# A change to a kernel

A Trainium2 kernel in raw Bass. Each change is traced through the code before it is run; then its result is given, and at the end why.

## The inputs

From the reference program:

~~~python
D_MODEL = 1024
BATCH = 1
SEQ = 256
DEPTH = 2
D_MIX = D_MODEL
GLA_WIDTH = D_MODEL // 4
N_GLA_HEADS = 4
GLA_DV = GLA_WIDTH // N_GLA_HEADS
GLA_DK = GLA_DV // 2
GLA_Q = N_GLA_HEADS * GLA_DK
GLA_V = N_GLA_HEADS * GLA_DV
GLA_RANK = 16
GATE_TEMP = 16.0
GLA_CHUNK = 64
DIFF_WIDTH = D_MODEL // 2
DIFF_DQK = 64
N_DIFF_HEADS = DIFF_WIDTH // (2 * DIFF_DQK)
DIFF_DV = 2 * DIFF_DQK
DIFF_QK = N_DIFF_HEADS * 2 * DIFF_DQK
DIFF_V = N_DIFF_HEADS * DIFF_DV
Q_BLOCK = 128
NUM_BUCKETS = 32
MAX_DISTANCE = 128
CONV_CH = D_MODEL // 4
CONV_K = 31
D_FF = 2816
PLE_DIM = 256
NORM_EPS = 1e-6
IN_SPLIT_SIZES = (GLA_Q, GLA_Q, GLA_V, GLA_V, GLA_RANK, GLA_RANK,
                  DIFF_QK, DIFF_QK, DIFF_V, CONV_CH, CONV_CH)
D_IN = GLA_Q * 2 + GLA_V * 2 + GLA_RANK * 2 + DIFF_QK * 2 + DIFF_V + CONV_CH * 2
kernel_name = "hybrid_gla_diffattn_conformer_encoder"
_drawn_inputs = setup_inputs
def setup_inputs(seed: int = 0) -> dict:
    key = jax.random.key(seed)
    ks = iter(jax.random.split(key, 40))
    def nrm(shape, scale):
        return jax.random.normal(next(ks), shape, jnp.float32) * scale
    def gain(shape):
        return 1.0 + 0.1 * jax.random.normal(next(ks), shape, jnp.float32)
    L = DEPTH
    return {
        "x": nrm((BATCH, SEQ, D_MODEL), 1.0),
        "p": nrm((DEPTH, BATCH, SEQ, PLE_DIM), 1.0),
        "ffn1_norm": gain((L, D_MODEL)),
        "ffn1_w_gate": nrm((L, D_MODEL, D_FF), D_MODEL ** -0.5),
        "ffn1_w_up": nrm((L, D_MODEL, D_FF), D_MODEL ** -0.5),
        "ffn1_w_down": nrm((L, D_FF, D_MODEL), D_FF ** -0.5),
        "mix_norm": gain((L, D_MODEL)),
        "w_in": nrm((L, D_MODEL, D_IN), D_MODEL ** -0.5),
        "w_out": nrm((L, D_MIX, D_MODEL), D_MIX ** -0.5),
        "gla_gk_up_f": nrm((L, GLA_RANK, GLA_Q), GLA_RANK ** -0.5),
        "gla_gk_bias_f": nrm((L, GLA_Q), 0.1),
        "gla_gk_up_b": nrm((L, GLA_RANK, GLA_Q), GLA_RANK ** -0.5),
        "gla_gk_bias_b": nrm((L, GLA_Q), 0.1),
        "gla_out_norm": gain((L, GLA_DV)),
        "diff_q_norm": gain((L, DIFF_DQK)),
        "diff_k_norm": gain((L, DIFF_DQK)),
        "diff_lambda": nrm((L, 4, DIFF_DQK), 0.1),
        "diff_out_norm": gain((L, DIFF_DV)),
        "rel_bias": nrm((NUM_BUCKETS, N_DIFF_HEADS, 2), 0.5),
        "conv_dw_w": nrm((L, CONV_K, CONV_CH), CONV_K ** -0.5),
        "conv_dw_b": nrm((L, CONV_CH), 0.02),
        "conv_norm_g": gain((L, CONV_CH)),
        "conv_norm_b": nrm((L, CONV_CH), 0.02),
        "ffn2_norm": gain((L, D_MODEL)),
        "ffn2_w_gate": nrm((L, D_MODEL, D_FF), D_MODEL ** -0.5),
        "ffn2_w_up": nrm((L, D_MODEL, D_FF), D_MODEL ** -0.5),
        "ffn2_w_down": nrm((L, D_FF, D_MODEL), D_FF ** -0.5),
        "ple_norm": gain((L, D_MODEL)),
        "ple_w_gate": nrm((L, D_MODEL, D_MODEL), D_MODEL ** -0.5),
        "ple_w_proj": nrm((L, PLE_DIM, D_MODEL), PLE_DIM ** -0.5),
    }
def setup_inputs(seed=0):
    import zlib
    import numpy as np
    out = dict(_drawn_inputs(seed))
    spreads = {}
    factors = {'gla_gk_bias_f': 6.095,
     'gla_gk_bias_b': 6.301,
     'conv_dw_b': 4.321,
     'conv_norm_b': 7.814,
     'ple_norm': 2.776}
    for name, (base, spread) in spreads.items():
        noise = np.random.default_rng([zlib.crc32(name.encode()), seed]).standard_normal(out[name].shape)
        drawn = base * np.exp(spread * noise) if base else spread * noise
        out[name] = __import__('jax').numpy.asarray(drawn.astype(out[name].dtype))
    for name, factor in factors.items():
        out[name] = (out[name] * factor).astype(out[name].dtype)
    return out
~~~

## The kernel

This version passes the check below. Parts that the changes do not touch are left out, as marked.

~~~python
from contextlib import ExitStack
import numpy as np
import concourse.bass as bass
from concourse import mybir
P = 128
DEPTH, SEQ, D = 2, 256, 1024
D_FF, D_IN, PLE_DIM = 2816, 2848, 256
TOKS = SEQ // P
KD = D // P
HEADS, DK, DV, CHUNK = 4, 32, 64, 64
DIFF_DQK, DIFF_DV = 64, 128
CONV_K, CONV_PAD = 31, 15
BUCKETS, MAX_DISTANCE = 32, 128
EPS = 1e-6
C_Q, C_K, C_V, C_O, C_LOW, C_DQ, C_DK, C_DV, C_CA, C_CG = 0, 128, 256, 512, 768, 800, 1312, 1824, 2336, 2592
# ... lines 16 to 20 left out
M_BM, M_RST, M_TRI, M_N = 0, 256, 768, 1280
# ... lines 22 to 38 left out
def trunk(nc, x, pt, gains, small, consts, masks, rel, w_gate, w_up, w_down, w_in, w_out, ple_gate, ple_proj, out,
# ... lines 40 to 45 left out
    at = [16512]
    def place(name, shape, dt=f32, offset=None):
        n = 4 * int(np.prod(shape[1:]))
        n += -n % 32
        if offset is None:
            offset = at[0]
            at[0] += n
        return nc.alloc_sbuf_tensor_at(name, shape, dt, offset=offset)
# ... lines 54 to 59 left out
    a1_at = at[0]
# ... lines 61 to 63 left out
    XS = place("XS", [P, TOKS, 512])
    ACC = XS
    SQ = place("SQ", [P, TOKS, 512])
    h_at = at[0]
    H = place("H", [P, 3, TOKS, 256])
    SG = place("SG", [P, TOKS, 256])
    GB = place("GB", [P, D])
    PT = place("PT", [P, 2, SEQ])
    PTS = [place(f"PT{s}", [P, 2, SEQ], f32r) for s in ("hi", "lo")]
    SM = place("SM", [P, S_N])
    CN = place("CN", [P, K_N])
    CM = place("CM", [P, M_N])
    wb_at = at[0]
    WB = place("WB", [P, 8, WIN])
    U = place("U", [P, 2, SEQ + 2 * CONV_PAD])
    STAT = place("STAT", [P, 128])
    assert at[0] <= 229344, at[0]
    PJ = place("PJ", [P, TOKS, D_IN], offset=ht_at)
    g_at = ht_at + 4 * TOKS * D_IN
    QK = place("QK", [P, 2, SEQ], offset=g_at)
    B = place("B", [P, 2, SEQ], offset=g_at + 2048)
    GA = place("GA", [P, 2, SEQ], offset=g_at + 2 * 2048)
    EP = place("EP", [P, 2, SEQ], offset=g_at + 3 * 2048)
    EN = place("EN", [P, 2, SEQ], offset=g_at + 4 * 2048)
    KET = place("KET", [P, 4, P], offset=g_at + 5 * 2048)
    LOW = place("LOW", [32, SEQ], offset=g_at + 6 * 2048)
    ST = place("ST", [P, 2, 3, 256], offset=g_at + 6 * 2048 + 1024)
    TG = place("TG", [P, 2, 256], offset=g_at + 6 * 2048 + 1024 + 6144)
    assert g_at + 6 * 2048 + 1024 + 6144 + 2048 <= ht_at + 2 * 4 * (D_FF // P) * SEQ
    VR = place("VR", [P, SEQ], offset=g_at + 4 * 2048)[:]
    AS = [place(f"AS{h}", [P, 512], offset=a0_at + 2048 * h) for h in range(4)]
    YC = place("YC", [P, 2, SEQ], offset=a0_at + 8192)
    DIAG = [place("DIAG0", [P, 2 * TAPS_PE[0], P], offset=g_at), place("DIAG1", [P, 2 * TAPS_PE[1], P], offset=a0_at + 10240)]
# ... lines 97 to 103 stand in the diff
    ident = CN[:, K_ID:K_ID + P]
    SS = STAT[:, 0:4]
    MS = STAT[:, 4:6]
    RS = STAT[:, 6:8]
    TT = STAT[:, 8:16]
    DC = STAT[:, 16:24]
    QS = STAT[:, 24:40]
    KS = STAT[:, 40:56]
    MX = STAT[:, 56:60]
    NX = STAT[:, 60:64]
    SUMS = STAT[:, 64:80]
    RC = STAT[:, 80:96]
    CF = STAT[:, 96:98]
    NLAM = STAT[:, 98:99]
    LE = STAT[:, 99:101]
    YS = STAT[:, 104:112]
    ZS = STAT[:, 112:120]
    LD = STAT[:, 120:122]
    bank = [nc.alloc_psum_tensor(f"bank{i}", [P, 512], f32) for i in range(8)]
    with ExitStack() as ctx:
        class Signal:
            def __init__(self, name, per_layer, primed=0):
                self.sem = ctx.enter_context(nc.semaphore(name))
                self.per_layer, self.primed = per_layer, primed
            def at(self, layer, n):
                return layer * self.per_layer + (self.primed + n)
        passed = {e: ctx.enter_context(nc.semaphore(f"passed_{e}")) for e in ("sp", "pool", "dve")}
        raw_ready = [Signal(f"raw_ready{i}", 32 * (UNITS // RING)) for i in range(RING)]
        hi_ready = Signal("hi_ready", UNITS)
        lo_ready = Signal("lo_ready", UNITS, RING)
        w_used = Signal("w_used", UNITS, RING)
        x_loaded = ctx.enter_context(nc.semaphore("x_loaded"))
        x_rest_loaded = ctx.enter_context(nc.semaphore("x_rest_loaded"))
# ... lines 137 to 157 left out
        silu_ready = Signal("silu_ready", 2 * 2 * CHUNKS)
        h_ready = Signal("h_ready", 2 * 2 * CHUNKS, 6)
        act_step = Signal("act_step", act_steps)
        dve_step = Signal("dve_step", dve_steps)
        proj_ready = Signal("proj_ready", 12)
        cg_tanh = Signal("cg_tanh", 2)
        conv_u = Signal("conv_u", 2)
        conv_uT = Signal("conv_uT", 1)
        conv_in = Signal("conv_in", 1)
        conv_step = Signal("conv_step", 2 * sum(TAPS_AT) + 1)
        diag_ready = Signal("diag_ready", 2)
        conv_pe = Signal("conv_pe", 1)
        ln_mean = Signal("ln_mean", 1)
        ln_centred = Signal("ln_centred", 1)
        ln_sq = Signal("ln_sq", 1)
        ln_var = Signal("ln_var", 1)
        ln_sd = Signal("ln_sd", 1)
        ln_rstd = Signal("ln_rstd", 1)
        ln_y = Signal("ln_y", 1)
        conv_tanh = Signal("conv_tanh", 1)
        conv_act = Signal("conv_act", 1)
        conv_hi = Signal("conv_hi", 1)
        conv_lo = Signal("conv_lo", 1)
        qk_T = Signal("qk_T", 1)
        qk_ready = Signal("qk_ready", 1)
        low_T = Signal("low_T", 1)
        low_ready = Signal("low_ready", 1)
        z_psum = Signal("z_psum", 1)
        z_abs = Signal("z_abs", 1)
        z_min = Signal("z_min", 1)
        z_log = Signal("z_log", 1)
        b_ready = Signal("b_ready", 1)
# ... lines 190 to 198 stand in the diff
        gla_a = Signal("gla_a", 4)
        ds_psum = Signal("ds_psum", 4)
        ds_read = Signal("ds_read", 4)
        st_ready = Signal("st_ready", 1)
        gla_o = Signal("gla_o", 2)
        gla_sq = Signal("gla_sq", 2)
        gla_ms = Signal("gla_ms", 1)
        gla_sd = Signal("gla_sd", 1)
        gla_y = Signal("gla_y", 1)
        dqk_sq = Signal("dqk_sq", 2)
        dqk_ms = Signal("dqk_ms", 2)
        dqk_sd = Signal("dqk_sd", 2)
        dqk_n = Signal("dqk_n", 2)
        dqk_T = Signal("dqk_T", 4)
        dqk_ready = Signal("dqk_ready", 4)
        lam_d = Signal("lam_d", 1)
        lam_e = Signal("lam_e", 1)
        sc_psum = Signal("sc_psum", 4)
        sc_biased = Signal("sc_biased", 4)
        p_ready = Signal("p_ready", 4)
        w_ready = Signal("w_ready", 4)
        wT_psum = Signal("wT_psum", 4)
        wT_ready = Signal("wT_ready", 4)
        o_psum = Signal("o_psum", 4)
        o_scaled = Signal("o_scaled", 1)
        o_sq = Signal("o_sq", 1)
        o_ms = Signal("o_ms", 1)
        o_sd = Signal("o_sd", 1)
        o_y = Signal("o_y", 1)
        pt_hi = Signal("pt_hi", 1)
        pt_lo = Signal("pt_lo", 1)
        pg_tanh = Signal("pg_tanh", 4)
        pg_mul = Signal("pg_mul", 4)
        wg_v = w_gate.rearrange("j l (k p) n -> (j l) p k n", p=P)
        wu_v = w_up.rearrange("j l (k p) n -> (j l) p k n", p=P)
        wd_v = w_down.rearrange("j l (k p) n -> j l p k n", p=P)
        win_v = w_in.rearrange("l (k p) n -> l p k n", p=P)
        wout_v = w_out.rearrange("l (k p) n -> l p k n", p=P)
        pg_v = ple_gate.rearrange("l (k p) n -> l p k n", p=P)
        pp_v = ple_proj.rearrange("l (k p) n -> l p k n", p=P)
        OUT_K = ((0, 1, 6, 7), (2, 3, 4, 5))
        unit_words = {}
        for f in (0, 1):
            for c in range(2 * CHUNKS):
                unit_words[U_FFN[f] + c] = 2048
            for d in range(14):
                unit_words[U_FFN[f] + 22 + d] = 512 * DOWN[d % 7]
        for g, (_, n) in enumerate(GROUPS):
            unit_words[U_IN + 2 * g] = unit_words[U_IN + 2 * g + 1] = 4 * n
        for u in (*range(U_OUT, U_OUT + 4), *range(U_PP, UNITS + 2)):
            unit_words[u] = 2048
        PAIR = [(0, 1), (2, 3), (6, 7)]
        G_PAIR = [PAIR[1], PAIR[0]]
        def xhalf(half):
            return slice(512 * half, 512 * half + 512)
        def n_gu(f, c):
            return f * (CHUNKS + 2 + 8) + c
        N_DOWN = (CHUNKS, 2 * CHUNKS + 10)
        N_IN, N_OUT = CHUNKS + 2, CHUNKS + 8
        N_PG = 2 * CHUNKS + 12
        ENDS = {1: [(N_DOWN[0] + h, U_FFN[0] + 22 + 7 * h + 6) for h in (0, 1)],
                2: [(N_OUT + h, U_OUT + 2 + h) for h in (0, 1)],
                3: [(N_DOWN[1] + h, U_FFN[1] + 22 + 7 * h + 6) for h in (0, 1)],
                4: [(N_PG + h, U_PG + 2 * h + 1) for h in (0, 1)]}
        ACC_PAIR = {1: (PAIR[2], PAIR[0]), 2: (PAIR[0], PAIR[1]), 3: (PAIR[2], PAIR[1]), 4: (PAIR[1], PAIR[1])}
        PP_PAIR = (PAIR[0], PAIR[2])
        def product_done(layer, n_first, last_unit, tok):
            if tok == 0:
                return gemm_tok0.sem, gemm_tok0.at(layer, n_first + 1)
            return w_used.sem, w_used.at(layer, last_unit + 1)
        block = ctx.enter_context(nc.Block())
        @block.sync
        def _(sp):
            sp.dma_start(CN[:], consts).then_inc(const_loaded, 16)
            sp.dma_start(X[:, :, xhalf(0)], x[:, :, xhalf(0)]).then_inc(x_loaded, 16)
            layer = 0
            def load(us, i, pieces):
                sp.wait_ge(lo_ready.sem, lo_ready.at(layer, 6 * i + (us + 1 - RING)))
                sp.sem_inc(passed["sp"], 1)
                for dst, src in pieces:
                    sp.dma_start(dst, src).then_inc(raw_ready[us % RING].sem, 16)
            def slot(us, k, n):
                return raw[us % RING][:, 0:k * n].rearrange("p (k n) -> p k n", k=k)
            def chunk(cs, i, u0, row):
                n0 = 768 * i + 256 * cs
                for kh in (0, 1):
# ... lines 285 to 289 left out
            with sp.Fori(0, DEPTH) as layer:
                def ffn(f):
# ... lines 292 to 298 left out
                    for half in (0, 1):
                        k0 = 0
                        for d, n in enumerate(DOWN):
# ... lines 302 to 307 left out
                for g, (c0, n) in enumerate(GROUPS):
# ... lines 309 to 313 left out
                for kh in (0, 1):
                    for half in (0, 1):
                        u = U_OUT + 2 * kh + half
                        s = slot(u, 4, 512)
                        load(u, 0, [(s[:, 2 * j:2 * j + 2],
                                     wout_v[layer, :, OUT_K[kh][2 * j]:OUT_K[kh][2 * j] + 2, xhalf(half)])
                                    for j in (0, 1)])
                ffn(1)
                s = slot(U_PP, 2, 1024)
                load(U_PP, 0, [(s[:, j:j + 1], pp_v[layer, :, j:j + 1, :]) for j in (0, 1)])
                for half in (0, 1):
                    for kh in (0, 1):
                        u = U_PG + 2 * half + kh
                        s = slot(u, 4, 512)
                        load(u, 0, [(s[:, 2 * j:2 * j + 2], pg_v[layer, :, 4 * kh + 2 * j:4 * kh + 2 * j + 2, xhalf(half)])
                                    for j in (0, 1)])
                chunk(0, 0, UNITS, layer + 1)
            for half in (0, 1):
                for tok in (0, 1):
                    sp.wait_ge(x_half.sem, x_half.at(DEPTH - 1, 12 + 2 * half + tok + 1))
                    sp.dma_start(out[:, tok, xhalf(half)], X[:, tok, xhalf(half)]).then_inc(y_stored, 16)
            sp.wait_ge(y_stored, 64)
        @block.gpsimd
        def _(pool):
            pool.dma_start(ON[:], rel).then_inc(once_loaded, 16)
            pool.dma_start(GB[:], gains[0:1, :].partition_broadcast(P)).then_inc(gain_ready.sem, 16)
            pool.wait_ge(rt_copied, 1)
            pool.wait_ge(hi_ready.sem, 20)
            pool.dma_start(scratch.ap(), RT[:].unsqueeze(1).to_broadcast([8, P, 512])).then_inc(rel_stored, 16)
            pool.wait_ge(rel_stored, 16)
            pool.dma_start(WB[:], bass.AP(scratch, P - 1, [[511, P], [512 * P, 8], [1, WIN]])).then_inc(rel_loaded, 16)
            pool.dma_start(CM[:], masks).then_inc(masks_loaded, 16)
            with pool.Fori(0, DEPTH) as layer:
# ... lines 347 to 368 stand in the diff
                            nc.gpsimd.memset(AS[h][:], 0.0).then_inc(as_zero.sem, 1)
        @block.scalar
        def _(act):
            one, eps = CN[:, K_ONE1:K_ONE1 + 1], CN[:, K_EPS:K_EPS + 1]
            act.wait_ge(const_loaded, 16)
            act.wait_ge(rel_psum, 1)
            nc.scalar.activation(RT[:], bank[0][0:8, :], ACT.Copy).then_inc(rt_copied, 1)
            layer = 0
            chain = [0]
            def link(ins):
                chain[0] += 1
                ins.then_inc(act_step.sem, 1)
                act.wait_ge(act_step.sem, act_step.at(layer, chain[0]))
            def split(u, i=0):
                act.wait_ge(w_used.sem, w_used.at(layer, 6 * i + (u + 1 - RING)))
                act.wait_ge(raw_ready[u % RING].sem, raw_ready[u % RING].at(layer, 64 * i + 32 * (u // RING + 1)))
                n = unit_words[u]
                nc.scalar.activation(whi[u % RING][:, 0:n], raw[u % RING][:, 0:n], ACT.Copy).then_inc(hi_ready.sem, 1)
            def fill_hi(dst, n, b, gain=1.0):
                act.wait_ge(tp_full.sem, tp_full.at(layer, n + 1))
                src = bank[b][:]
                if len(dst.shape) == 3:
                    src = src.rearrange("p (k t) -> p k t", k=dst.shape[1])
                nc.scalar.activation(dst, src, ACT.Copy, scale=gain).then_inc(tp_hi.sem, 1)
            def norm_fill(q, j, A):
                half, tok = j // 2, j % 2
                fill_hi(A[0][:, 4 * half:4 * half + 4, P * tok:P * tok + P], F_NORM[q] + j, 4 + tok)
            def square(q, half, tok):
                act.wait_ge(x_half.sem, x_half.at(layer, 4 * q - 4 + (2 * half + tok + 1) if q else 0))
                if q:
                    act.wait_ge(rstd_ready.sem, rstd_ready.at(layer, q))
                if 4 * q + 2 * half + tok >= 2:
                    act.wait_ge(sq_done.sem, sq_done.at(layer, 4 * q + 2 * half + tok - 1))
# ... lines 402 to 407 left out
            with act.Fori(0, DEPTH) as layer:
# ... lines 409 to 457 left out
                def evacuate(g):
                    c0, n = GROUPS[g]
                    for tok in (0, 1):
# ... lines 461 to 463 left out
                        nc.scalar.activation(PJ[:, tok, c0:c0 + n], bank[G_PAIR[g % 2][tok]][:, 0:n], ACT.Copy,
                                             scale=RS[:, tok:tok + 1]).then_inc(proj_ready.sem, 1)
                def square_qk(i, c0):
                    for tok in (0, 1):
                        act.wait_ge(proj_ready.sem, proj_ready.at(layer, 2 * (1 + i) + tok + 1))
                        if i:
                            act.wait_ge(dqk_ms.sem, dqk_ms.at(layer, 1))
                        ins = nc.scalar.activation(SQ[:, tok, :], PJ[:, tok, c0:c0 + 512], ACT.Square)
# ... lines 472 to 503 left out
                for tok in (0, 1):
                    act.wait_ge(proj_ready.sem, proj_ready.at(layer, tok + 1))
                    nc.scalar.activation(PJ[:, tok, C_CG:C_CG + 256], PJ[:, tok, C_CG:C_CG + 256], ACT.Tanh,
# ... lines 507 to 526 left out
                for tok in (0, 1):
                    act.wait_ge(proj_ready.sem, proj_ready.at(layer, 6 + tok + 1))
                    nc.scalar.activation(TG[:, tok, :], PJ[:, tok, C_O:C_O + 256], ACT.Tanh,
# ... lines 530 to 561 left out
                nc.scalar.activation(KET[:].rearrange("p a b -> p (a b)"), bank[4][:], ACT.Copy).then_inc(ket_ready.sem, 1)
# ... lines 563 to 591 left out
                for t in (0, 1):
                    ins = nc.scalar.activation(SQ[:, t, :], PJ[:, t, C_DQ:C_DQ + 512], ACT.Square)
# ... lines 594 to 631 left out
        def _(dve):
# ... lines 633 to 650 left out
            def fill_lo(hi, lo, n, b, gain=None):
# ... lines 652 to 657 left out
                else:
                    ins = nc.vector.scalar_tensor_tensor(lo, src, gain, hi.bitcast(f32), ALU.mult, ALU.subtract)
# ... lines 660 to 664 left out
            def update(q, half, tok):
# ... lines 666 to 668 left out
                nc.vector.scalar_tensor_tensor(xv, bank[ACC_PAIR[q][half][tok]][:], 1.0 if q == 2 else 0.5, xv,
                                               ALU.mult, ALU.add).then_inc(x_half.sem, 1)
            def scaled(q, half, tok):
# ... lines 672 to 676 left out
                nc.vector.tensor_tensor(XS[:, tok, :], X[:, tok, xhalf(half)], GB[:, xhalf(half)],
                                        ALU.mult).then_inc(xs_ready.sem, 1)
# ... lines 679 to 684 left out
            with dve.Fori(0, DEPTH) as layer:
                def head(q, A, u):
# ... lines 687 to 700 left out
                    nc.vector.tensor_scalar(MS, MS, 1 / D, EPS, ALU.mult, ALU.add).then_inc(ms_ready.sem, 1)
                def head_rstd(q):
# ... lines 703 to 705 left out
                    else:
                        link(nc.vector.reciprocal(RS, MS))
                        nc.vector.tensor_scalar(RS, RS, 0.5, None, ALU.mult).then_inc(rstd_ready.sem, 1)
                def hidden(f, c, i=0):
                    for tok in (0, 1):
                        dve.wait_ge(silu_ready.sem, silu_ready.at(layer, 6 * i + (2 * (f * CHUNKS + c) + tok + 1)))
                        nc.vector.scalar_tensor_tensor(H[:, c % 3, tok, :], bank[PAIR[c % 3][tok]][:, 256:512],
                                                       RS[:, tok:tok + 1], SG[:, tok, :],
                                                       ALU.mult, ALU.mult).then_inc(h_ready.sem, 1)
# ... lines 715 to 747 left out
                def conv(n):
                    for tap in range(taps[0], taps[0] + n):
                        for ct in (0, 1):
# ... lines 751 to 753 left out
                            if tap == 0:
                                ins = nc.vector.tensor_scalar(acc, src, w, SM[:, S_CB + ct:S_CB + ct + 1], ALU.mult, ALU.add)
                            else:
                                dve.wait_ge(conv_step.sem, conv_step.at(layer, 2 * tap + ct - 1))
                                ins = nc.vector.scalar_tensor_tensor(acc, src, w, acc, ALU.mult, ALU.add)
                            ins.then_inc(conv_step.sem, 1)
                    taps[0] += n
                def ms_qk(i):
# ... lines 762 to 764 left out
                    nc.vector.tensor_scalar(S_, S_, 1 / DIFF_DQK, EPS, ALU.mult, ALU.add).then_inc(dqk_ms.sem, 1)
                def norm_qk(i, c0):
# ... lines 767 to 769 left out
                    for tok in (0, 1):
                        v = PJ[:, tok, c0:c0 + 512].rearrange("p (g d) -> p g d", d=DIFF_DQK)
                        r = S_[:, 8 * tok:8 * tok + 8].unsqueeze(2).to_broadcast([P, 8, DIFF_DQK])
                        ins = nc.vector.tensor_tensor(v, v, r, ALU.mult)
# ... lines 774 to 777 left out
                for j in (0, 1):
                    o = S_LP + 128 * j
                    ins = nc.vector.tensor_tensor_reduce(out=TG[:, j, 0:64], in0=SM[:, o:o + 64], in1=SM[:, o + 64:o + 128],
                                                         scale=1.0, scalar=0.0, op0=ALU.mult, op1=ALU.add,
                                                         accum_out=LD[:, j:j + 1])
                ins.then_inc(lam_d.sem, 1)
                nc.vector.tensor_scalar(SM[:, S_GQ:S_GQ + 1], SM[:, S_GQ:S_GQ + 1], DIFF_DQK ** -0.5, None, ALU.mult)
                nc.vector.tensor_scalar(SM[:, S_GGLA:S_GGLA + 1], SM[:, S_GGLA:S_GGLA + 1], 0.5, None, ALU.mult)
                link(nc.vector.tensor_tensor(SM[:, S_GDIFF:S_GDIFF + 1], SM[:, S_GDIFF:S_GDIFF + 1],
                                             SM[:, S_ONE_LAM:S_ONE_LAM + 1], ALU.mult))
                split(39)
                def masked(h):
                    dve.wait_ge(gla_sc.sem, gla_sc.at(layer, h + 1))
                    dve.wait_ge(as_zero.sem, as_zero.at(layer, h + 1))
                    dve.sem_inc(passed["dve"], 1)
                    nc.vector.copy_predicated(AS[h][:], CM[:, M_TRI:M_TRI + 512].bitcast(u32),
                                              bank[(2, 3, 0, 1)[h]][:]).then_inc(gla_a.sem, 1)
                def biased(h):
# ... lines 796 to 800 left out
                    dve.sem_inc(passed["dve"], 1)
# ... lines 802 to 809 left out
                    nc.vector.tensor_scalar(NX, MX, -1.0, None, ALU.mult).then_inc(sc_biased.sem, 1)
                def combine(h):
# ... lines 812 to 814 left out
                    link(nc.vector.scalar_tensor_tensor(CF, SUMS[:, 4 * h:4 * h + 2], NLAM, r[:, 2:4], ALU.mult, ALU.mult))
                    for t in (0, 1):
                        ins = nc.vector.scalar_tensor_tensor(SP[:, h % 2, t, :], SP[:, h % 2, 2 + t, :], CF[:, t:t + 1],
                                                             SP[:, h % 2, t, :], ALU.mult, ALU.add)
                    ins.then_inc(w_ready.sem, 1)
                bm = CM[:, M_BM:M_BM + 256]
                bm2 = bm.unsqueeze(1).to_broadcast([P, 2, 256])
                def b2(b):
                    return bank[b][:].rearrange("p (a e) -> p a e", a=2)
                split(40)
                for tok in (0, 1):
                    dve.wait_ge(cg_tanh.sem, cg_tanh.at(layer, tok + 1))
                    a = PJ[:, tok, C_CA:C_CA + 256]
                    nc.vector.scalar_tensor_tensor(a, PJ[:, tok, C_CG:C_CG + 256], 1.0, a, ALU.add,
                                                   ALU.mult).then_inc(conv_u.sem, 1)
# ... lines 830 to 845 left out
                for tok in (0, 1):
                    dve.wait_ge(go_tanh.sem, go_tanh.at(layer, tok + 1))
                    a = PJ[:, tok, C_O:C_O + 256]
                    ins = nc.vector.scalar_tensor_tensor(a, TG[:, tok, :], 1.0, a, ALU.add, ALU.mult)
# ... lines 850 to 858 left out
                dve.wait_ge(rel_loaded, 16)
                biased(0)
                dve.wait_ge(z_min.sem, z_min.at(layer, 1))
                dve.wait_ge(z_log.sem, z_log.at(layer, 1))
                bb, ga = B[:].rearrange("p a b -> p (a b)"), GA[:].rearrange("p a b -> p (a b)")
                link(nc.vector.tensor_tensor(ga, bb, ga, ALU.subtract))
                dve.wait_ge(masks_loaded, 16)
                link(nc.vector.tensor_tensor_scan(bb, CM[:, M_RST:M_RST + 512], ga, 0.0, ALU.mult, ALU.add))
                link(nc.vector.tensor_copy(TT, bb.rearrange("p (n c) -> p n c", c=CHUNK)[:, :, CHUNK - 1]))
                tb = TT.unsqueeze(2).to_broadcast([P, 8, CHUNK])
                b3, g3 = (v.rearrange("p (n c) -> p n c", c=CHUNK) for v in (bb, ga))
                link(nc.vector.tensor_tensor(g3[:, 4:8], g3[:, 4:8], tb[:, 4:8], ALU.add))
                link(nc.vector.tensor_tensor(b3[:, 4:8], g3[:, 4:8], b3[:, 4:8], ALU.subtract))
                nc.vector.tensor_tensor(g3, tb, b3, ALU.subtract).then_inc(b_ready.sem, 1)
                dve.wait_ge(lam_e.sem, lam_e.at(layer, 1))
                link(nc.vector.tensor_tensor(NLAM, LE[:, 1:2], LE[:, 0:1], ALU.subtract))
                link(nc.vector.tensor_tensor(NLAM, NLAM, SM[:, S_LAM:S_LAM + 1], ALU.subtract))
                combine(0)
                biased(1)
                dve.wait_ge(qk_ready.sem, qk_ready.at(layer, 1))
                dve.wait_ge(e_ready.sem, e_ready.at(layer, 1))
                q2 = QK[:, 0:1, :].to_broadcast([P, 2, SEQ])
                k2 = QK[:, 1:2, :].to_broadcast([P, 2, SEQ])
                nc.vector.tensor_tensor(GA[:], k2, GA[:], ALU.mult)
                nc.vector.scalar_tensor_tensor(EP[:], q2, DK ** -0.5, EP[:], ALU.mult, ALU.mult)
                nc.vector.tensor_tensor(EN[:], k2, EN[:], ALU.mult).then_inc(gated_ready.sem, 1)
                conv(TAPS_AT[7])
                split(48)
                combine(1)
                biased(2)
                conv(TAPS_AT[8])
                for h in range(4):
                    masked(h)
                biased(3)
                combine(2)
                dve.wait_ge(ds_psum.sem, ds_psum.at(layer, 1))
                nc.vector.tensor_tensor(ST[:, 0, 0:2, :], b2(2), bm2, ALU.mult).then_inc(ds_read.sem, 1)
                dve.wait_ge(ds_psum.sem, ds_psum.at(layer, 2))
                nc.vector.tensor_tensor(ST[:, 0, 2, :], bank[3][:, 0:256], bm, ALU.mult).then_inc(ds_read.sem, 1)
                dve.wait_ge(ds_psum.sem, ds_psum.at(layer, 3))
                nc.vector.tensor_tensor(ST[:, 1, 0, :], bank[0][:, 256:512], bm, ALU.mult).then_inc(ds_read.sem, 1)
                dve.wait_ge(ds_psum.sem, ds_psum.at(layer, 4))
                nc.vector.tensor_tensor(ST[:, 1, 1:3, :], b2(1), bm2, ALU.mult).then_inc(ds_read.sem, 1)
                dve.wait_ge(ds_read.sem, ds_read.at(layer, 4))
                for dst, src, n in ((1, 0, 1), (2, 1, 2)):
                    nc.vector.scalar_tensor_tensor(ST[:, 0, dst, :], ST[:, 0, src, :], DC[:, n:n + 1], ST[:, 0, dst, :],
                                                   ALU.mult, ALU.add)
                    nb = 3 - n
                    ins = nc.vector.scalar_tensor_tensor(ST[:, 1, 2 - dst, :], ST[:, 1, 2 - src, :],
                                                         DC[:, 4 + nb:5 + nb], ST[:, 1, 2 - dst, :], ALU.mult, ALU.add)
                    if dst == 1:
                        link(ins)
                ins.then_inc(st_ready.sem, 1)
                conv(TAPS_AT[9])
                combine(3)
                dve.wait_ge(conv_pe.sem, conv_pe.at(layer, 1))
                dve.wait_ge(conv_step.sem, conv_step.at(layer, 2 * sum(TAPS_AT)))
                nc.vector.tensor_tensor(ACC[:, 0, :], ACC[:, 0, :], bank[4][:], ALU.add).then_inc(conv_step.sem, 1)
                dve.wait_ge(ln_mean.sem, ln_mean.at(layer, 1))
                a2 = ACC[:, 0, :].rearrange("p (c t) -> p c t", c=2)
                nc.vector.tensor_tensor(a2, a2, bank[4][:, 0:SEQ].unsqueeze(1).to_broadcast([P, 2, SEQ]),
                                        ALU.subtract).then_inc(ln_centred.sem, 1)
                split(49)
                dve.wait_ge(gla_sq.sem, gla_sq.at(layer, 2))
                link(nc.vector.tensor_reduce(YS.rearrange("p (t h) -> p t h", t=2),
                                             SQ[:, 1, :].rearrange("p (t h e) -> p t h e", t=2, h=4), AX.X, ALU.add))
                nc.vector.tensor_scalar(YS, YS, 1 / DV, EPS, ALU.mult, ALU.add).then_inc(gla_ms.sem, 1)
                for t in (0, 1):
                    go = PJ[:, t, C_O:C_O + 256]
                    ins = nc.vector.tensor_tensor(PJ[:, t, 0:256], bank[2 + t][:, 0:256], go, ALU.mult)
                link(ins)
                dve.wait_ge(gla_sd.sem, gla_sd.at(layer, 1))
                link(nc.vector.reciprocal(YS, YS))
                for t in (0, 1):
                    v = PJ[:, t, 0:256].rearrange("p (h e) -> p h e", h=4)
                    ins = nc.vector.tensor_tensor(v, v, YS[:, 4 * t:4 * t + 4].unsqueeze(2).to_broadcast([P, 4, DV]), ALU.mult)
                ins.then_inc(gla_y.sem, 1)
                dve.wait_ge(ln_sd.sem, ln_sd.at(layer, 1))
                nc.vector.reciprocal(VR, VR).then_inc(ln_rstd.sem, 1)
                dve.wait_ge(ln_rstd.sem, ln_rstd.at(layer, 1))
                nc.vector.tensor_tensor(a2, a2, VR.unsqueeze(1).to_broadcast([P, 2, SEQ]),
                                        ALU.mult).then_inc(ln_y.sem, 1)
# ... lines 941 to 944 left out
                for t in (0, 1):
                    v = PJ[:, t, C_DQ:C_DQ + 512].rearrange("p (h e) -> p h e", h=4)
                    ins = nc.vector.tensor_tensor(v, bank[6 + t][:].rearrange("p (h e) -> p h e", h=4),
                                                  rc[:, :, 0, t:t + 1].to_broadcast([P, 4, DIFF_DV]), ALU.mult)
# ... lines 949 to 951 left out
                link(nc.vector.scalar_tensor_tensor(yc, ACC[:, 0, :], 1.0, yc, ALU.add, ALU.mult))
                nc.vector.tensor_scalar(yc, yc, 0.5, None, ALU.mult).then_inc(conv_act.sem, 1)
                dve.wait_ge(o_sq.sem, o_sq.at(layer, 1))
                link(nc.vector.tensor_reduce(ZS, SQ[:].rearrange("p t (h e) -> p (t h) e", e=DIFF_DV), AX.X, ALU.add))
                nc.vector.tensor_scalar(ZS, ZS, 1 / DIFF_DV, EPS, ALU.mult, ALU.add).then_inc(o_ms.sem, 1)
# ... lines 957 to 962 left out
                for t in (0, 1):
                    v = PJ[:, t, C_DQ:C_DQ + 512].rearrange("p (h e) -> p h e", h=4)
                    ins = nc.vector.tensor_tensor(v, v, ZS[:, 4 * t:4 * t + 4].unsqueeze(2).to_broadcast([P, 4, DIFF_DV]),
                                                  ALU.mult)
                ins.then_inc(o_y.sem, 1)
                split(50)
                for i, b in enumerate((5, 6)):
# ... lines 970 to 985 left out
                for half in (0, 1):
                    if half == 0:
                        split(92)
                    for tok in (0, 1):
# ... lines 990 to 992 left out
                        nc.vector.scalar_tensor_tensor(SQ[:, tok, :], SQ[:, tok, :], 1.0, bank[PP_PAIR[half][tok]][:],
                                                       ALU.add, ALU.mult).then_inc(pg_mul.sem, 1)
                        dve.wait_ge(pg_mul.sem, pg_mul.at(layer, 2 * half + tok + 1))
                        xv = X[:, tok, xhalf(half)]
                        nc.vector.scalar_tensor_tensor(xv, SQ[:, tok, :], 0.5, xv, ALU.mult, ALU.add).then_inc(x_half.sem, 1)
# ... lines 998 to 1006 left out
        def _(pe):
# ... lines 1008 to 1013 left out
            def product(out, a, k, tok, slot, j, n, n_cols, first, last, col=0):
                t = slice(P * tok, P * tok + P)
                c = slice(n * j + col, n * j + col + n_cols)
                nc.tensor.matmul(out, a[0][:, k, t], whi[slot][:, c], start=first, stop=False)
                nc.tensor.matmul(out, a[0][:, k, t], wlo[slot][:, c], start=False, stop=False)
                return nc.tensor.matmul(out, a[1][:, k, t], whi[slot][:, c], start=False, stop=last)
            def unit_tok0(u, a, ks, pair, first, last, n=512, i=0):
                pe.wait_ge(lo_ready.sem, lo_ready.at(layer, 6 * i + (u + 1)))
                for j, k in enumerate(ks):
                    ins = product(bank[pair[0]][:, 0:n], a, k, 0, u % RING, j, n, n,
                                  first and j == 0, last and j == len(ks) - 1)
                if last:
                    ins.then_inc(gemm_tok0.sem, 1)
            def unit_tok1(u, a, ks, pair, first, last, n=512):
                for j, k in enumerate(ks):
                    ins = product(bank[pair[1]][:, 0:n], a, k, 1, u % RING, j, n, n,
                                  first and j == 0, last and j == len(ks) - 1)
# ... lines 1031 to 1034 left out
            def fill(n, b, blocks, waited):
                pe.wait_ge(tp_lo.sem, tp_lo.at(layer, n - waited))
                for j, src in enumerate(blocks):
# ... lines 1038 to 1045 left out
            with pe.Fori(0, DEPTH) as layer:
# ... lines 1047 to 1052 left out
                def ffn(f):
# ... lines 1054 to 1072 left out
                    for half in (0, 1):
                        k0 = 0
                        pair = ACC_PAIR[q + 1][half]
                        for d, n in enumerate(DOWN):
# ... lines 1077 to 1090 left out
                def group(g):
# ... lines 1092 to 1098 left out
                    if g >= 2:
                        pe.wait_ge(proj_ready.sem, proj_ready.at(layer, 2 * (g - 2) + 2))
# ... lines 1101 to 1107 left out
                def transposes(b, blocks, signal, rows=P):
                    for j, src in enumerate(blocks):
                        ins = nc.tensor.transpose(bank[b][0:rows, P * j:P * j + P], src, ident)
                    ins.then_inc(signal.sem, 1)
                def proj_unit(u):
                    g, kh = (u - U_IN) // 2, (u - U_IN) % 2
                    pe.wait_ge(proj_ready.sem, proj_ready.at(layer, 2 * (g - 2) + 2))
                    n, pair = GROUPS[g][1], G_PAIR[g % 2]
                    unit(u, A0, range(4 * kh, 4 * kh + 4), pair, kh == 0, kh == 1, n)
                def diff_scores(h):
                    if h:
                        pe.wait_ge(sc_biased.sem, sc_biased.at(layer, h))
                    for t in (0, 1):
                        for m in (0, 1):
                            r = slice(64 * m, 64 * m + 64)
# ... lines 1123 to 1125 left out
                def gla_scores(h):
                    r = slice(DK * h, DK * h + DK)
                    for d in (0, 1):
                        for tok in (0, 1):
                            o = P * (2 * d + tok)
                            t = slice(P * tok, P * tok + P)
# ... lines 1132 to 1141 left out
                def values(h):
                    pe.wait_ge(wT_ready.sem, wT_ready.at(layer, h + 1))
                    for t in (0, 1):
                        for kt in (0, 1):
                            ins = nc.tensor.matmul(bank[6 + t][:, DIFF_DV * h:DIFF_DV * h + DIFF_DV],
                                                   WT[h % 2][:, P * (2 * kt + t):P * (2 * kt + t) + P],
                                                   PJ[:, kt, C_DV + DIFF_DV * h:C_DV + DIFF_DV * h + DIFF_DV],
# ... lines 1149 to 1165 left out
                transposes(6, [PJ[:, tok, C_CA + P * ct:C_CA + P * ct + P] for ct in (0, 1) for tok in (0, 1)], conv_uT)
# ... lines 1167 to 1169 left out
                for i in (0, 1):
                    transposes(4 + i, [PJ[:, tok, C_DQ + 256 * i + P * h:C_DQ + 256 * i + P * h + P]
                                       for h in (0, 1) for tok in (0, 1)], dqk_T)
                group(3)
                proj_unit(U_IN + 8)
                pe.wait_ge(dqk_n.sem, dqk_n.at(layer, 2))
                pe.wait_ge(conv_in.sem, conv_in.at(layer, 1))
                for i in (0, 1):
                    transposes(6 + i, [PJ[:, tok, C_DK + 256 * i + P * h:C_DK + 256 * i + P * h + P]
                                       for h in (0, 1) for tok in (0, 1)], dqk_T)
                pe.wait_ge(proj_ready.sem, proj_ready.at(layer, 8))
                pe.wait_ge(dqk_ready.sem, dqk_ready.at(layer, 2))
                transposes(4, [PJ[:, tok, C_LOW:C_LOW + 32] for tok in (0, 1)], low_T, 32)
                proj_unit(U_IN + 9)
                pe.wait_ge(low_ready.sem, low_ready.at(layer, 1))
                pe.wait_ge(small_ready.sem, small_ready.at(layer, 16))
                for d in (0, 1):
                    ins = nc.tensor.matmul(bank[5][:, SEQ * d:SEQ * d + SEQ], SM[0:32, S_UP + P * d:S_UP + P * d + P],
                                           LOW[:], start=True, stop=True)
                ins.then_inc(z_psum.sem, 1)
                pe.wait_ge(dqk_ready.sem, dqk_ready.at(layer, 4))
                diff_scores(0)
                proj_unit(U_IN + 10)
                pe.wait_ge(proj_ready.sem, proj_ready.at(layer, 10))
                transposes(4, [PJ[:, tok, c:c + P] for c in (C_Q, C_K) for tok in (0, 1)], qk_T)
                diff_scores(1)
                proj_unit(U_IN + 11)
                diff_scores(2)
                transpose_w(0)
                pe.wait_ge(gated_ready.sem, gated_ready.at(layer, 1))
                transposes(4, [GA[:, d, P * tok:P * tok + P] for d in (0, 1) for tok in (0, 1)], ket_T)
                for h in range(4):
                    if h == 2:
                        pe.wait_ge(proj_ready.sem, proj_ready.at(layer, 12))
# ... lines 1204 to 1215 stand in the diff
                pe.wait_ge(st_ready.sem, st_ready.at(layer, 1))
                for tok in (0, 1):
                    o = bank[2 + tok]
                    for d in (0, 1):
                        for h in range(4):
                            nc.tensor.matmul(o[:, DV * h:DV * h + DV], AS[h][:, P * (2 * d + tok):P * (2 * d + tok) + P],
                                             PJ[:, tok, C_V + DV * h:C_V + DV * h + DV],
                                             start=d == 0 and h == 0, stop=False, skip_group_check=True)
                    for par in (0, 1):
                        n = 2 * tok + par
                        r = slice(64 * par, 64 * par + 64)
                        for d, s in ((0, n - 1), (1, n)):
                            if 0 <= s <= 2:
                                ins = nc.tensor.matmul(o[r, 0:256], EP[:, d, CHUNK * n:CHUNK * n + CHUNK], ST[:, d, s, :],
                                                       start=False, stop=True, skip_group_check=True)
                    ins.then_inc(gla_o.sem, 1)
                    if tok == 0:
                        pe.wait_ge(conv_step.sem, conv_step.at(layer, 2 * sum(TAPS_AT) + 1))
                        for ct in (0, 1):
                            ins = nc.tensor.matmul(bank[4][:, 0:SEQ], ones, ACC[:, 0, SEQ * ct:SEQ * ct + SEQ],
                                                   start=ct == 0, stop=ct == 1)
                        ins.then_inc(ln_mean.sem, 1)
                pe.wait_ge(ln_sq.sem, ln_sq.at(layer, 1))
                for ct in (0, 1):
                    ins = nc.tensor.matmul(bank[4][:, SEQ:2 * SEQ], ones, SQ[:, 0, SEQ * ct:SEQ * ct + SEQ],
                                           start=ct == 0, stop=ct == 1)
                ins.then_inc(ln_var.sem, 1)
                pe.wait_ge(sc_biased.sem, sc_biased.at(layer, 4))
                values(0)
                transpose_w(2)
                values(1)
                pe.wait_ge(gla_y.sem, gla_y.at(layer, 1))
                pe.wait_ge(ln_sd.sem, ln_sd.at(layer, 1))
                fill(F_Y, 4, [PJ[:, tok, P * k:P * k + P] for k in (0, 1) for tok in (0, 1)], 0)
# ... lines 1250 to 1271 left out
                for i, b in enumerate((5, 6)):
                    fill(F_Y + 1 + i, b, [PJ[:, tok, C_DQ + P * (2 * i + h):C_DQ + P * (2 * i + h) + P]
# ... lines 1274 to 1312 left out
def kernel(x, p, ffn1_norm, ffn1_w_gate, ffn1_w_up, ffn1_w_down, mix_norm, w_in, w_out,
# ... lines 1314 to 1340 left out
    m[:, M_RST:M_RST + 512] = (np.arange(512) % CHUNK != 0)[None, :]
    same = i[:, None] // CHUNK == i[None, :] // CHUNK
# ... lines 1343 to 1372 left out
~~~

## The check

Each version is built for the chip and then run in the instruction-level simulator with its race detector on. The run must end, and the outputs must be finite and agree with the reference within bounds. A version can fail by a data race, a semaphore race, a deadlock, NaN or inf, wrong values, a read of memory that it has not written, or a refusal by the build. The simulator fills memory that was never written with NaN and refuses most reads of bytes that still belong to an earlier tile.

## Change 1, to the kernel above

~~~diff
--- before.py
+++ after.py
@@ -97,7 +97,6 @@
     assert TAPS_PE[0] <= 6 and TAPS_PE[1] <= 6 and sum(TAPS_AT) + sum(TAPS_PE) == CONV_K
     QT, KT = (place(n, [P, 4, SEQ], offset=a1_at + 8192 * i) for i, n in enumerate(("QT", "KT")))
     WT = [place(f"WT{i}", [P, 512], offset=a1_at + 8192 * i + 4096) for i in (0, 1)]
-    V2 = [place(f"V2_{t}", [P, 2, 256], offset=a1_at + 8192 * t + 6144) for t in (0, 1)]
     SP = place("SP", [P, 2, 4, SEQ], offset=h_at)
     ON = place("ON", [BUCKETS, I_N], offset=wb_at)
     RT = place("RT", [8, 512], offset=wb_at + 4096)
@@ -190,9 +189,7 @@
         e_ready = Signal("e_ready", 1)
         gated_ready = Signal("gated_ready", 1)
         go_tanh = Signal("go_tanh", 2)
-        v2_zero = Signal("v2_zero", 1)
         as_zero = Signal("as_zero", 4)
-        v2_ready = Signal("v2_ready", 1)
         ket_T = Signal("ket_T", 1)
         ket_ready = Signal("ket_ready", 1)
         gla_sc = Signal("gla_sc", 4)
@@ -347,22 +344,10 @@
                 pool.wait_ge(x_half.sem, x_half.at(layer, 0))
                 pool.dma_start(SM[:], small[layer]).then_inc(small_ready.sem, 16)
                 pool.dma_start(PT[:], pt[layer]).then_inc(pt_ready.sem, 16)
-                for t in (0, 1):
-                    last = nc.gpsimd.memset(V2[t][:], 0.0)
-                last.then_inc(v2_zero.sem, 1)
                 for q in (1, 2, 3, 4):
                     pool.wait_ge(xs_ready.sem, xs_ready.at(layer, 4 * q))
                     pool.dma_start(GB[:], gains[bass.ds(4 * layer + q, 1), :].partition_broadcast(P)).then_inc(gain_ready.sem, 16)
                     if q == 1:
-                        pool.wait_ge(proj_ready.sem, proj_ready.at(layer, 10))
-                        pool.wait_ge(v2_zero.sem, v2_zero.at(layer, 1))
-                        pool.sem_inc(passed["pool"], 1)
-                        for t in (0, 1):
-                            for par in (0, 1):
-                                r = slice(64 * par, 64 * par + 64)
-                                last = nc.gpsimd.tensor_copy(V2[t][r, par, :], PJ[r, t, C_V:C_V + 256])
-                        last.then_inc(v2_ready.sem, 1)
-                        pool.wait_ge(v2_ready.sem, v2_ready.at(layer, 1))
                         pool.wait_ge(w_used.sem, w_used.at(layer, U_OUT))
                         pool.sem_inc(passed["pool"], 1)
                         for h in range(4):
@@ -1204,12 +1189,14 @@
                     gla_scores(h)
                 transpose_w(1)
                 diff_scores(3)
-                pe.wait_ge(v2_ready.sem, v2_ready.at(layer, 1))
                 pe.wait_ge(ket_ready.sem, ket_ready.at(layer, 1))
                 for i in range(4):
                     pe.wait_ge(gla_a.sem, gla_a.at(layer, i + 1))
-                    nc.tensor.matmul(bank[(2, 3, 0, 1)[i]][:], KET[:, i, :], V2[i % 2][:].rearrange("p a b -> p (a b)"),
-                                     start=True, stop=True).then_inc(ds_psum.sem, 1)
+                    for par in ((0, 1), (0,), (1,), (0, 1))[i]:
+                        r = slice(CHUNK * par, CHUNK * par + CHUNK)
+                        ins = nc.tensor.matmul(bank[(2, 3, 0, 1)[i]][:, 256 * par:256 * par + 256], KET[r, i, :],
+                                               PJ[r, i % 2, C_V:C_V + 256], start=True, stop=True)
+                    ins.then_inc(ds_psum.sem, 1)
                 conv_taps(0)
                 conv_taps(1)
                 ones = CN[:, K_ONE:K_ONE + P]
~~~

### Trace

1. The diff, hunk by hunk.
 - Placement: drops `V2`, two [P,2,256] buffers at `a1_at + 8192 * t + 6144`.
 - Signals: drops `v2_zero` and `v2_ready`.
 - Pool: drops the two memsets of `V2`, the waits on `proj_ready` 10 and `v2_zero`, one `sem_inc(passed["pool"], 1)`, four copies PJ to `V2`, and the self-wait on `v2_ready`.
 - PE: drops the wait on `v2_ready`. The single K=128, N=512 matmul per `i` becomes one or two K=64, N=256 matmuls from `KET[r, i, :]` and `PJ[r, i % 2, C_V:C_V + 256]` into halves of banks 2, 3, 0, 1. `ds_psum` rises once per `i`.

2. Space and names. `V2` had an explicit `offset`, and `place` advances `at[0]` only when `offset is None`, so no later address moves. Its bytes, 6144 to 8191 of each A1 half, lie after QT/KT (4096 bytes) and WT (2048 bytes). No printed line after the change names `V2`, `v2_zero` or `v2_ready`.

3. Do the new products compute the same sums? Formerly `V2[t][r, par, :]` held V on rows 64*par to 64*par+63 and zero on the other 64 rows. Column block `par` of the old product was therefore the sum over those 64 rows alone. The new call gives the operands [64,128] and [64,256], with an output of [128,256] at column 256*par. With `KET` filled from `for d in (0, 1) for tok in (0, 1)`, block i is d = i//2, tok = i%2, which agrees with `PJ[r, i % 2, ...]`. The contraction is equal; only additions of zero have gone.

4. Are the halves that are no longer written ever read?
 - i=0: par 0 and 1 write bank 2, columns 0:512. DVE reads `b2(2)`, all 512.
 - i=1: par 0 writes bank 3, 0:256. DVE reads `bank[3][:, 0:256]`.
 - i=2: r is 64:128, par 1 writes bank 0, 256:512. DVE reads `bank[0][:, 256:512]`.
 - i=3: both halves of bank 1 are written. DVE reads `b2(1)`.
 
 Each read range equals the written range. The ST slots are S0, S1 of tok 0 and S2 of tok 1 forward, then S1 of tok 0 and S2, S3 of tok 1 backward, unchanged. The stale scores in bank 3, 256:512 and bank 0, 0:256 have no printed reader in this stage.

5. Accumulate bits. For i=0 the par=1 matmul carries `start=True` on bank 2, where par=0 has just written. The Trainium skill's PSUM page says such a first matmul clears the written-bits over the whole 2 KiB bank on its quadrants, and not the data. Does anything accumulate onto par 0 afterwards? No: each half is one complete matmul with `start=True, stop=True`. The data survives for DVE. The later output product on banks 2 and 3 opens with `start=d == 0 and h == 0`, which clears the bank again; h = 1, 2, 3 then overwrite their disjoint columns and d=1 adds. Nothing is lost.

6. Operand legality. `KET` and `PJ` are both f32 by `place`'s default, in SBUF. Each pair of operands starts at the same partition, 0 or 64, with 64 rows. Output starts at partition 0, has 128 partitions, and 256 fp32 columns stay inside one bank. Row bases other than 0 are already in `gla_scores`, which has `r = slice(DK * h, DK * h + DK)`.

7. Who orders PJ's V columns before PE's read? The removed pool copy waited on `proj_ready` 10, and PE got the order through `v2_ready`. PE itself now must have it. Before the qk transposes PE runs `pe.wait_ge(proj_ready.sem, proj_ready.at(layer, 10))`, and inside the score loop at h == 2 it waits for 12, all six groups times two tokens. Both lines precede the new matmuls in PE's program. ACT's evacuation of every PJ column, rows of both chunks, is then complete. The value 12*layer+12 cannot be met by an earlier layer's increments, as `per_layer` is 12.

8. KET and the banks. `ket_ready` is still waited on, and ACT wrote all 512 columns of KET in one activation. For i = 0, 1, 2, 3 `gla_a` 1 to 4 covers DVE's masked read of banks 2, 3, 0, 1 before each is overwritten. PE's own earlier scores in those banks precede that read.

9. Completion. `ins.then_inc(ds_psum.sem, 1)` is on the last matmul only: par 1 for i=0 and i=3. DVE then reads the par 0 half as well. The skill's TensorE page says matmuls complete in program order and that one increment on the last tile is sound, row tiles included. Counts are 1, 2, 3, 4 per layer against `per_layer` 4, and DVE waits for 1 to 4.

10. Two row tiles in one bank. For i=0, rows 0:64 write bank 2 columns 0:256 and rows 64:128 write bank 2 columns 256:512, back to back with no wait between; i=3 does so in bank 1. Does this collide? The skill's PSUM page warns that TensorE writes from different row tiles into one bank and quadrant at the same time raise a collision on the chip. That is a genuine hardware hazard here. `gla_scores` gives no counterexample, since h appears to go with its own bank; the bank lines of `diff_scores` are left out. Whether the simulator overlaps row tiles, or reports two writes of the same in-order engine to disjoint columns, is not shown. As a byte-level race between engines there is none. This remains the open risk.

11. Pool after the removal. The q=1 branch is now `wait_ge(w_used.sem, w_used.at(layer, U_OUT))`, then the sem_inc, then the AS memsets. Does AS, over A0, lose an order? U_OUT units used means PE has finished all reads of A0 for the input projection, and those products needed both hi and lo fills, so their writers are done. The former `proj_ready` 10 added no reader of A0. The `as_zero` counts stay 1 to 4.

12. Other waits on the removed chain. `passed["pool"]` rises once fewer per layer, and no printed line waits on it. GB's DMAs have `xs_ready` before them, PT and SM have `x_half`. The removal only takes away waits, so no cycle can be added: PE's new products need `gla_a` from DVE, which needs `gla_sc` and `as_zero`, both earlier than these matmuls.

13. Reuse of PJ. PE reads V again in the output product after these matmuls, so whatever guarded V's next overwrite on that read guards the new, earlier one too. DVE's later write `PJ[:, t, 0:256]` covers Q and K columns, while V is 256:512.

14. Weighing. Values, halves, bits, counts and order all hold. The riskiest new access is PE's direct read of PJ's V, closed by `proj_ready.at(layer, 10)` and 12 on PE. The one fault candidate is the pair of row tiles in banks 2 and 1, a possible bank conflict that would be reported as B. With disjoint columns on one in-order engine, the more likely forecast is a pass.

Verdict before the run: it passes the check (chance of passing: 75 in 100).

### Result

The version failed with a data race.

~~~text
PsumBankConflict: PSUM bank conflict (core 0): PE WRITE(bank2) and the earlier PE WRITE(bank2) both use PSUM bank 2, partitions 0-31, and nothing orders them: the earlier instruction is PE instruction #1231 and engine PE is only synchronized with PE instructions through #1210. PSUM collision: two Tensor Engine matmuls from different row tiles (stationary operands at SBUF partitions 0 and 64, tiling mode 64x128) write the same PSUM bank quadrant (partitions 0-127 and 0-127) without ordering. The PE array runs different row tiles of one tiling mode concurrently; on trn2 this is NRT error 1004 (PSUM_COLLISION) at 4 or more fp32 columns per matmul and silently wrong sums at 1-2 columns.
Prior Instruction I-4813 :  PE Matmult wait:S[gla_a]>=R[PE_tmp_4728] out=[dt.float32@bank2_set:[[512, 128], [1, 256]]] in=[dt.float32@PJ_79_set+256:[[5696, 64], [1, 256]], dt.float32@KET_85_set:[[512, 64], [1, 128]]] start_tensor_calc=True stop_tensor_calc=True tile_size=(64, 128) tile_position=(0, 0) 
Current Instruction I-4814 :  PE Matmult out=[dt.float32@bank2_set+256:[[512, 128], [1, 256]]] in=[dt.float32@PJ_79_set+364800:[[5696, 64], [1, 256]], dt.float32@KET_85_set+32768:[[512, 64], [1, 128]]] start_tensor_calc=True stop_tensor_calc=True tile_size=(64, 128) tile_position=(64, 0)  update:S[ds_psum]++1
~~~

## Trying a fix

Step 10 found this: instructions I-4813 and I-4814 are the `i=0` pair, from `KET` partitions 0 and 64, both writing `bank2`. Only I-4814 raises `ds_psum`. The `i=3` pair repeats the slip in bank 1. Each par 1 product needs a wait on its par 0 product's completion.

~~~diff
--- before.py
+++ after.py
@@ -195,4 +195,5 @@
         gla_sc = Signal("gla_sc", 4)
         gla_a = Signal("gla_a", 4)
+        ds_half = Signal("ds_half", 2)
         ds_psum = Signal("ds_psum", 4)
         ds_read = Signal("ds_read", 4)
@@ -1197,4 +1198,7 @@
                         ins = nc.tensor.matmul(bank[(2, 3, 0, 1)[i]][:, 256 * par:256 * par + 256], KET[r, i, :],
                                                PJ[r, i % 2, C_V:C_V + 256], start=True, stop=True)
+                        if par == 0 and i in (0, 3):
+                            ins.then_inc(ds_half.sem, 1)
+                            pe.wait_ge(ds_half.sem, ds_half.at(layer, 1 + i // 3))
                     ins.then_inc(ds_psum.sem, 1)
                 conv_taps(0)
~~~

The par 1 product in banks 2 and 1 now starts only after its par 0 product completes. `ds_half` rises twice per layer and is waited on at 1 and 2, so its count closes. `ds_psum` still rises four times. The added semaphore replaces two removed ones. PE waits on its own earlier instruction, so no cycle forms. The remaining risk is an order that the removed pool copies gave to some left-out line; the printed waits show none. Chance of passing: 90 in 100.

The patched version passed the check.

The run confirms that waiting on `ds_half` between the two products removes the reported conflict, and the check found no second fault; the patched version was not run on a chip. The patch cures the fault. It gives up the overlap of par 0 with par 1 for `i` = 0 and 3, and keeps the removal of `V2`. Both waits went in together, so no run tested the `i` = 3 wait alone.

## Why change 1 failed

By the PSUM page of the Trainium skill, different row tiles may not write one bank and quadrant at the same time; disjoint columns do not help. Before the change, one matmul used all 128 rows of `KET[:, i, :]` for the whole bank, so no second row tile existed. The chip would fail too: the page gives error 1004 at 4 or more fp32 columns per matmul, and here there are 256.

The trace in hindsight. Step 10 found the exact pair and called it "a genuine hardware hazard". It then left it open because "Whether the simulator overlaps row tiles, or reports two writes of the same in-order engine to disjoint columns, is not shown". Step 14 went on to forecast a pass from "disjoint columns on one in-order engine". Its claim that order holds is false for the `i` = 0 and `i` = 3 pairs, and the riskiest new access was those pairs' writes, not PE's read of V.

Neither reason answers the rule, which goes by bank and quadrant, not by byte, and leaves the synchronization to software. In-order completion, rightly used in step 9 for the `ds_psum` increment, does not stop two row tiles from overlapping; the TensorE page gives about 4 ns between their starts.

The printed loop settled it: `((0, 1), (0,), (1,), (0, 1))[i]` puts both row halves into one bank for `i` = 0 and 3, and `pe.wait_ge(gla_a.sem, ...)` stands outside the inner loop. The patched version puts a wait inside it. Steps 3, 4 and 9 on values, halves and counts hold.

To carry over. When a full-height matmul is split into row slices of its operands, check that no two slices at different start partitions in one tiling mode write the same PSUM bank and quadrant without a wait or an explicit drain between them, even at disjoint columns.
